# A change to a kernel

A Trainium2 kernel in Tile. Each change is traced through the code before it is run; then its result is given, and at the end why.

## The inputs

From the reference program:

~~~python
D_MODEL = 1024
BATCH = 1
SEQ = 512
DEPTH = 1
D_POOL = D_MODEL
POOL_GROUPS = 4
POOL_GROUP_DIM = D_POOL // POOL_GROUPS
POOL_WINDOWS = (2, 4, 8, 16)
D_MLSTM = D_MODEL
MLSTM_HEADS = 4
HEAD_DIM = D_MLSTM // MLSTM_HEADS
N_DIRS = 2
CONV_WIDTH = 5
CHUNK = 128
N_BRANCHES = 2
EPS = 1e-6
NEG_INIT = -1e30
SPLIT_SIZES = (D_POOL, D_POOL, D_MLSTM, D_MLSTM, D_MLSTM, D_MLSTM, D_MLSTM,
               2 * N_DIRS * MLSTM_HEADS, D_MODEL, D_MODEL)
D_IN = 2 * D_POOL + 5 * D_MLSTM + 2 * N_DIRS * MLSTM_HEADS + N_BRANCHES * D_MODEL
DEPTH_2 = 2
HEAD_DIM_2 = 64
A_Q_HEADS = 6
A_KV_HEADS = 2
WINDOW = 128
B_HEADS = 6
MOBA_BLOCK = 256
MOBA_TOPK = 3
MOBA_Q_CHUNK = 64
C_HEADS = 12
FOX_Q_BLOCK = 128
MEM_HEADS = 4
MEM_LEN = 256
EVEN_MIX = (A_Q_HEADS + B_HEADS + MEM_HEADS) * HEAD_DIM_2
ODD_MIX = (C_HEADS + MEM_HEADS) * HEAD_DIM_2
EVEN_IN = sum(EVEN_SPLIT)
ODD_IN = sum(ODD_SPLIT)
N_ALIBI = A_Q_HEADS + B_HEADS
NEG = -1e30
SCALE = HEAD_DIM_2 ** -0.5
def setup_inputs(seed=0):
    out = dict(first_inputs(seed))
    for name, value in second_inputs(seed + 1).items():
        if name != "x":
            out[name + "_2"] = value
    return out
def setup_inputs(seed=0):
    import zlib
    import numpy as np
    out = dict(_drawn_inputs(seed))
    spreads = {}
    factors = {'conv_qk_b': 8.0,
     'b_igate': 8.0,
     'e_norm_2': 8.0,
     'e_qk_norm_2': 8.0,
     'e_sinks_2': 5.937,
     'e_mem_norm_2': 8.0,
     'o_norm_2': 8.0,
     'o_qk_norm_2': 8.0,
     'o_mem_norm_2': 8.0}
    for name, (base, spread) in spreads.items():
        noise = np.random.default_rng([zlib.crc32(name.encode()), seed]).standard_normal(out[name].shape)
        drawn = base * np.exp(spread * noise) if base else spread * noise
        out[name] = __import__('jax').numpy.asarray(drawn.astype(out[name].dtype))
    for name, factor in factors.items():
        out[name] = (out[name] * factor).astype(out[name].dtype)
    return out
~~~

## The kernel

This version passes the check below. Parts that the changes do not touch are left out, as marked.

~~~python
from collections import deque
from contextlib import ExitStack
import concourse.bass as bass
import concourse.tile as tile
from concourse import mybir
F32 = mybir.dt.float32
F32R = mybir.dt.float32r
BF16 = mybir.dt.bfloat16
I32 = mybir.dt.int32
AF = mybir.ActivationFunctionType
OP = mybir.AluOpType
AX = mybir.AxisListType
T = 512
NT = 4
DM = 1024
KD = 8
WMAX = 272
# ... lines 18 to 23 left out
def blk(j):
    return slice(j * 128, j * 128 + 128)
def pack(sizes):
    where, used = {}, []
    for k, n in sorted(sizes.items(), key=lambda e: -e[1]):
        b = next((b for b, u in enumerate(used) if u + n <= 512), None)
# ... lines 30 to 35 left out
class Net:
    def __init__(self, tc, a, out, stop=None):
        self.tc, self.nc, self.a, self.out, self.stop = tc, tc.nc, a, out, stop
        self.active, self.waiting = [], deque()
        self.splits = iter(())
    def weight_list(self):
        a = self.a
        L = []
        def add(label, *pieces):
            L.append((label, pieces))
        w = a["w_in"][0]
        col = lambda m, c, n=256: m[:, c:c + n]
        add("v0", col(w, 4096), col(w, 7168, 16))
        for h in range(4):
            add(f"q{h}", col(w, 2048 + 256 * h))
            add(f"o{h}", col(w, 5120 + 256 * h))
            add(f"k{h}", col(w, 3072 + 256 * h))
            add(f"z{h}", col(w, 6144 + 256 * h))
            if h:
                add(f"v{h}", col(w, 4096 + 256 * h))
        mix = a["pool_mix_w"][0].rearrange("g c d -> (g c) d")
        u = lambda g: add(f"u{g}", col(w, 256 * g))
        za = lambda g: add(f"za{g}", col(w, 1024 + 256 * g))
        za(0), za(1), u(0), u(1)
        gb = lambda c: add(f"gb{c}", col(w, 8208 + 256 * c))
        pb = lambda c: add(f"pb{c}", col(a["w_proj_mlstm"][0], 256 * c))
        gb(0)
        add("m01", mix[0:512])
        za(2), u(2), za(3), u(3), pb(0)
        add("m23", mix[512:1024])
        for c in range(4):
            if c:
# ... lines 68 to 78 stand in the diff
                         ("c4", 1024), ("c5", 1280), ("c3", 768), ("c6", 1536), ("zm", 2816), ("z2", 2560)):
            add(label, col(w, c))
        outs(a["e_w_out_2"][0])
        mem(a["o_w_mem_kv_2"][0])
        w = a["o_w_in_2"][0]
        qk = lambda p: add(f"qk{p}", col(w, 128 * p, 128), col(w, 768 + 128 * p, 128))
        z = lambda label, c: add(label, col(w, 2572 + 256 * c))
        cv = lambda c: add(f"cv{c}", col(w, 1536 + 256 * c))
        add("cm", col(w, 2304, 268))
        cv(0), qk(0), z("z0", 0), qk(1), cv(1), qk(2), z("z1", 1), qk(3), cv(2), qk(4), qk(5)
# ... lines 89 to 126 stand in the diff
    def w(self, label):
        i = self.w_i
        assert self.wlist[i][0] == label, (self.wlist[i][0], label)
        if self.split_i != i:
            self.splits = self.w_split(i)
        for _ in self.splits:
            pass
        r = self.wt
        self.w_i = i + 1
        if i + 1 < len(self.wlist):
            self.split_i = i + 1
            self.splits = self.w_split(i + 1)
        return r
    def tick(self):
        next(self.splits, None)
        if self.waiting and len(self.active) < 3 and (not self.active or self.active[-1][1] >= 4):
            self.active.append([self.waiting.popleft(), 0])
        for ch in list(self.active):
            ch[1] += 1
            try:
                next(ch[0])
            except StopIteration:
                self.active.remove(ch)
    def drain(self):
        while self.active or self.waiting:
            self.tick()
    def chain(self, g):
        self.waiting.append(g)
    def psum(self, tag):
        tag, bufs = ("all", 8)
        return self.pp.tile([128, 512], F32, name=tag, tag=tag, bufs=bufs)
    def units_ct(self, w, x, nk=KD, k0=0):
        wh, wl = w
        xh, xl = x
        mm = self.nc.tensor.matmul
        for c in range(2):
            ps = self.psum("mm")
            for k in range(nk):
                if k == nk // 2:
                    self.tick()
                a, b = wh[:, k0 + k, blk(c)], wl[:, k0 + k, blk(c)]
                mm(ps, a, xh[:, k, :], start=(k == 0), stop=False)
                mm(ps, a, xl[:, k, :], start=False, stop=False)
# ... lines 170 to 184 stand in the diff
            for tt in range(2):
                t = 2 * tp + tt
                if t in before:
                    before[t]()
                self.mm_tc(ps[:, tt, :], w, x, t, order=order)
                if not tt:
                    self.tick()
            yield tp, ps
            self.tick()
    def units_t(self, w, x, n=256, order=range(KD), before={}):
        for t in range(NT):
            if t in before:
                before[t]()
            ps = self.psum("att")[:, :n]
            self.mm_tc(ps, w, x, t, n=n, order=order)
            yield t, ps
            self.tick()
    def split(self, h, l, src):
        self.nc.scalar.copy(h, src)
        self.nc.vector.tensor_sub(l, src, h.bitcast(F32))
    def rstd(self, pool, ss, n, cols, name):
        r = pool.tile([128, cols], F32, name=name, bufs=3)
        g = self.nc.gpsimd
        g.tensor_scalar(r, ss, 1.0 / n, EPS, op0=OP.mult, op1=OP.add)
        g.tensor_tensor(r, r, self.mhalf[:, :cols], op=OP.pow)
        return r
    def load_g(self, pool, ap, bufs=1):
        g = pool.tile([128, DM], F32, name="gb", bufs=bufs)
        self.nc.sync.dma_start(g, bcast_rows(ap, 0, [[1, DM]]))
        return g
    def norm_a(self, pool, src, gb):
        nc = self.nc
        ss = pool.tile([128, 1], F32, name="ss", bufs=2)
        self.sumsq(pool, src, ss)
        r = self.rstd(pool, ss, DM, 1, "xr")
        xn = pool.tile([128, DM], F32, name="xn", bufs=2)
        nc.vector.scalar_tensor_tensor(xn, src, r, gb, op0=OP.mult, op1=OP.mult)
        return xn
    def norm_b(self, xn, x, t):
        nc = self.nc
        xh, xl = x
        for hf in range(2):
            ps = self.psum("tp").rearrange("p (a b) -> p a b", a=4)
            for k in range(4):
                nc.tensor.transpose(ps[:, k, :], xn[:, blk(4 * hf + k)], self.ident)
            d = (slice(None), slice(4 * hf, 4 * hf + 4), blk(t))
# ... lines 231 to 266 left out
        ps = self.psum("tp")
# ... lines 268 to 279 left out
        self.mlstm_g = lambda c: c2[:, 8 + c:9 + c]
# ... lines 281 to 283 left out
    def layer1(self):
# ... lines 285 to 289 left out
        with tc.tile_pool(name="zz", bufs=1, reuse_waits="tile") as zp:
            hp = pool(st, "heads")
# ... lines 292 to 299 left out
            with tc.tile_pool(name="pre", bufs=1, reuse_waits="tile", side="right") as pre, tc.manual_schedule():
                self.start1(pre, hp, x)
            yb = big(pool(right, "y1T", side="right"), "yb")
# ... lines 303 to 309 left out
            with tc.tile_pool(name="pool", bufs=1, reuse_waits="tile") as pl:
                self.pool_path(pl, zp, mp, zz, x, ya, yb)
        self.hn = pool(self.top, "hn")
        self.memp = pool(self.top, "memkv")
        self.left = ExitStack()
        self.mg = big(pool(self.left, "mrg"), "m")
# ... lines 316 to 326 left out
    def start1(self, pre, hp, x):
# ... lines 328 to 350 left out
        ss = pre.tile([128, NT, 2], F32, name="ss")
        junk = pre.tile([128, DM], F32, name="junk")
        half = lambda hf: slice(512 * hf, 512 * hf + 512)
        xn, pt, ps = {}, {}, {}
# ... lines 355 to 363 left out
        def norm(t):
            r = self.rstd(pre, ss[:, t, 0:1], DM, 1, "xr")
            xn[t] = pre.tile([128, DM], F32, name="xn", bufs=2)
# ... lines 367 to 369 left out
        def turn(t):
            for hf in range(2):
                pt[t, hf] = self.psum("tp").rearrange("p (a b) -> p a b", a=4)
                for k in range(4):
                    nc.tensor.transpose(pt[t, hf][:, k, :], xn[t][:, blk(4 * hf + k)], self.ident)
# ... lines 375 to 377 left out
        def mm(t, k0, k1):
            if not k0:
                ps[t] = self.psum("mm")[:, :272]
            self.mm_tc(ps[t], w, x, t, n=272, order=range(k0, k1), first=not k0, last=k1 == KD)
        def evac(t):
            p = ps[t]
            self.split(self.vt[0][:, t, :256], self.vt[1][:, t, :256], p[:, :256])
            nc.vector.tensor_copy(gc[:, t, :].rearrange("p (k d h) -> p k d h", k=2, d=2)[:, :, :, 0:4],
                                  p[:, 256:272].rearrange("p (d k h) -> p k d h", d=2, k=2))
# ... lines 387 to 425 left out
    def gates(self, hp, gc):
# ... lines 427 to 433 left out
        ps = self.psum("tp")
        for t in range(NT):
            nc.tensor.transpose(ps[:, blk(t)], gc[:, t, :], self.ident)
# ... lines 437 to 439 left out
        nc.vector.scalar_tensor_tensor(e[HI], f, -1.0, f, op0=OP.mult, op1=OP.max)
        nc.scalar.activation(e[HI], e[HI], AF.Exp, scale=-1.0)
        nc.scalar.activation(e[HI], e[HI], AF.Ln, bias=1.0)
        nc.vector.scalar_tensor_tensor(ls[LO], f, 0.0, e[HI], op0=OP.min, op1=OP.subtract)
        fw, bw = slice(0, 4), slice(32, 36)
        rev = lambda t: t[bw, ::-1]
        nc.vector.tensor_tensor_scan(F[fw], e[fw], ls[fw], 0.0, op0=OP.mult, op1=OP.add)
        nc.vector.tensor_tensor_scan(rev(F), e[bw], rev(ls), 0.0, op0=OP.mult, op1=OP.add)
# ... lines 448 to 451 left out
        self.mscr = self.tc.dram_tile([64, T], F32, name="mscr")
        nc.sync.dma_start(self.mscr, M[LO])
        nc.vector.tensor_add(F[LO], F[LO], M[LO])
        nc.scalar.activation(F[LO], F[LO], AF.Exp, scale=-1.0)
        for _ in range(8):
            yield
        ps = self.psum("tp").rearrange("p (a b c) -> p a b c", a=2, b=4)
        for t in range(NT):
            nc.tensor.transpose(ps[:, 0, t, :], g[LO, blk(t)], self.ident[:64, :64])
            nc.tensor.transpose(ps[:, 1, t, :], F[LO, blk(t)], self.ident[:64, :64])
        cc = hp.tile([128, 2, 4, 64], F32, name="ccol")
# ... lines 463 to 465 left out
    def conv_silu(self, hp, ps, ch, dst, c):
        nc = self.nc
        qp = self.qpad[c]
        nc.scalar.copy(qp[:, 2:T + 2], ps)
        acc = hp.tile([128, T], F32, name="acc", bufs=2)
        nc.scalar.activation(acc, ps, AF.Identity, scale=self.conv_w(2, ch), bias=self.conv_b(ch))
        for j in (0, 1, 3, 4):
            nc.vector.scalar_tensor_tensor(acc, qp[:, j:j + T], self.conv_w(j, ch), acc, op0=OP.mult, op1=OP.add)
        th = qp[:, 2:T + 2]
        nc.scalar.activation(th, acc, AF.Tanh, scale=0.5)
        nc.vector.scalar_tensor_tensor(acc, th, 1.0, acc, op0=OP.add, op1=OP.mult)
        self.split(dst[0][:, c, :], dst[1][:, c, :], acc)
    def head_units(self, hp, h, x, yb):
        nc = self.nc
        pair = lambda n: (hp.tile([128, 2, T], F32R, name=n + "h"), hp.tile([128, 2, T], F32R, name=n + "l"))
# ... lines 481 to 497 stand in the diff
                s = slice(2 * tp, 2 * tp + 2)
                self.split(self.vt[0][:, s, :256], self.vt[1][:, s, :256], ps)
    def mlstm(self, hp, h, q, k, G, yb):
        nc = self.nc
        mm = nc.tensor.matmul
        vh, vl = self.vt
        mb = hp.tile([128, 2, T], F32, name="mb", bufs=1)
        nc.sync.dma_start(mb, bcast_rows(self.mscr, h * T, [[32 * T, 2], [1, T]]))
        pH, pL = [], []
        for i in range(NT):
            ps = self.psum("att")
            for kt in range(2):
                mm(ps, k[0][:, kt, blk(i)], q[0][:, kt, :], start=(kt == 0), stop=False)
                mm(ps, k[0][:, kt, blk(i)], q[1][:, kt, :], start=False, stop=False)
                mm(ps, k[1][:, kt, blk(i)], q[0][:, kt, :], start=False, stop=(kt == 1))
            nf, nb = T - 128 * i, 128 * (i + 1)
            dd = hp.tile([128, 640], F32, name="dd", bufs=2)
            nc.scalar.activation(dd[:, :nf], mb[:, 0, 128 * i:], AF.Exp, scale=-1.0, bias=self.ccol(i, 0, h))
            nc.scalar.activation(dd[:, nf:], mb[:, 1, :nb], AF.Exp, scale=-1.0, bias=self.ccol(i, 1, h))
# ... lines 517 to 520 left out
            nc.vector.scalar_tensor_tensor(dd[:, :nf], ps[:, 128 * i:], 1.0 / 64, dd[:, :nf], op0=OP.mult, op1=OP.mult)
            nc.vector.scalar_tensor_tensor(dd[:, nf:], ps[:, :nb], 1.0 / 64, dd[:, nf:], op0=OP.mult, op1=OP.mult)
            h_ = hp.tile([128, 640], F32R, name=f"pH{i}")
            l_ = hp.tile([128, 640], F32R, name=f"pL{i}")
            self.split(h_, l_, dd)
# ... lines 526 to 530 left out
        for j in range(NT):
            po = []
            for d in range(2):
                p = self.psum("att")
                ii = range(j + 1) if d == 0 else range(j, NT)
                for i in ii:
                    c = 128 * (j - i) if d == 0 else T - 128 * i + 128 * j
                    cs = slice(c, c + 128)
                    mm(p[:, :258], pH[i][:, cs], vh[:, i, :], start=(i == ii[0]), stop=False)
                    mm(p[:, :258], pH[i][:, cs], vl[:, i, :], start=False, stop=False)
                    mm(p[:, :258], pL[i][:, cs], vh[:, i, :], start=False, stop=(i == ii[-1]))
                po.append(p)
            with self.tc.high_priority(offset=150):
                dn = hp.tile([128, 2], F32, name="dn", bufs=2)
                for d in range(2):
                    den = po[d][:, 256:257]
                    nc.vector.tensor_scalar(dn[:, d:d + 1], den, -1.0, self.encol(j, d, h), op0=OP.mult, op1=OP.max)
                    nc.vector.tensor_tensor(dn[:, d:d + 1], dn[:, d:d + 1], den, op=OP.max)
                nc.vector.reciprocal(dn, dn)
                hb = hp.tile([128, 256], F32, name="hb", bufs=4)
                hbs[j] = hb
                nc.scalar.activation(hb, po[0][:, :256], AF.Copy, scale=dn[:, 0:1])
                nc.vector.scalar_tensor_tensor(hb, po[1][:, :256], dn[:, 1:2], hb, op0=OP.mult, op1=OP.add)
                ss = hp.tile([128, 1], F32, name="hss", bufs=2)
# ... lines 555 to 561 stand in the diff
            yield
        pt = [self.psum("tp") for _ in range(2)]
        for j in range(NT):
            for c in range(2):
                nc.tensor.transpose(pt[c][:, blk(j)], hbs[j][:, blk(c)], self.ident)
            if j % 2:
# ... lines 568 to 576 stand in the diff
        for c, ps in self.units_ct(self.w(f"za{g}"), x):
            nc.scalar.activation(zz[:, c, :], ps, AF.Tanh, scale=0.5)
            nc.vector.scalar_tensor_tensor(zz[:, c, :], zz[:, c, :], 1.0, ps, op0=OP.add, op1=OP.mult)
        return zz
    def u_units(self, pl, g, x):
        nc = self.nc
        w = POOL_WINDOWS[g]
        r = (pl.tile([128, 2, T], F32R, name="plh", bufs=2), pl.tile([128, 2, T], F32R, name="pll", bufs=2))
        for c, ps in self.units_ct(self.w(f"u{g}"), x):
            u = pl.tile([128, 544], F32, name="u", bufs=2)
            nc.gpsimd.memset(u[:, 0:16], 0.0)
            nc.gpsimd.memset(u[:, 528:544], 0.0)
            nc.scalar.copy(u[:, 16:528], ps)
            s = pl.tile([128, 544], F32, name="s1", bufs=2)
            nc.vector.tensor_add(s[:, 1:544], u[:, 0:543], u[:, 1:544])
            lo, hi, step = 1, 544, 1
            while 2 * step < w:
                n = pl.tile([128, 544], F32, name="s2", bufs=2)
# ... lines 595 to 598 left out
            nc.vector.scalar_tensor_tensor(u[:, 16:528], s[:, 16:528], 1.0 / w, u[:, 16:528],
                                           op0=OP.mult, op1=OP.subtract)
            self.split(r[0][:, c, :], r[1][:, c, :], u[:, 16:528])
        return r
    def mix_units(self, w, g, pooled, zz, ya):
        nc = self.nc
        for c, ps in self.units_ct(w, pooled, nk=2, k0=2 * (g % 2)):
            z, ct = zz[:, c, :], 2 * g + c
            nc.vector.scalar_tensor_tensor(z, ps, self.pool_s(ct), z, op0=OP.mult, op1=OP.mult)
            self.split(ya[0][:, ct, :], ya[1][:, ct, :], z)
    def pool_path(self, pl, zp, mp, zz, x, ya, yb):
        nc = self.nc
        self.edge = edge = pl.tile([128, 4, 16], F32, name="edge")
        nc.gpsimd.memset(edge, 1.0)
        for g, w in enumerate(POOL_WINDOWS):
            for t in range(w // 2):
                nc.gpsimd.memset(edge[:, g, t:t + 1], w / (t + w // 2))
            for t in range(T - w // 2 + 1, T):
                nc.gpsimd.memset(edge[:, g, 16 - (T - t):17 - (T - t)], w / (T - t + w // 2))
        p = [self.u_units(pl, g, x) for g in range(2)]
# ... lines 619 to 623 left out
        for g in (2, 3):
            zz.append(self.za_units(zp, g, x))
            p.append(self.u_units(pl, g, x))
        self.m1 = self.proj_units(th, 1, 0, yb)
# ... lines 628 to 630 left out
    def gate_units(self, mp, br, c, x):
        th = mp.tile([128, 2, T], F32, name="mth", bufs=2)
        for e, ps in self.units_ct(self.w(f"g{'ab'[br]}{c}"), x):
            self.nc.scalar.activation(th[:, e, :], ps, AF.Tanh, scale=0.5, bias=self.merge_b(br, 2 * c + e))
        return th
    def proj_units(self, th, br, c, y):
        for e, ps in self.units_ct(self.w(f"p{'ab'[br]}{c}"), y):
            self.nc.vector.scalar_tensor_tensor(th[:, e, :], th[:, e, :], 1.0, ps, op0=OP.add, op1=OP.mult)
        return th
    def merge_half(self, mp, br, c, x, y):
        return self.proj_units(self.gate_units(mp, br, c, x), br, c, y)
    def out1(self, pool, scr):
# ... lines 643 to 661 stand in the diff
            nc.vector.scalar_tensor_tensor(X[t], X[t], r, xr, op0=OP.mult, op1=OP.add)
# ... lines 663 to 668 stand in the diff
        self.memT = m = (pool.tile([128, KD, 256], F32R, name="memh"), pool.tile([128, KD, 256], F32R, name="meml"))
        gb = self.load_g(pool, g, bufs=3)
        def load(t):
            mt = pool.tile([128, DM], F32, name="memx", bufs=1)
            nc.sync.dma_start(mt, self.a["mem_2"][0, blk(t), :])
            return mt
        mt = load(0)
        for t in range(2):
            for _ in range(2 if t else 5):
                yield
            xn = self.norm_a(pool, mt, gb)
            if not t:
                mt = load(1)
            for _ in range(3):
                yield
            self.norm_b(xn, m, t)
# ... lines 685 to 701 stand in the diff
        na, w = ps.shape[1:]
        qn = self.hn.tile([128, 2, w], F32, name=f"qn{w}", bufs=4)
        self.head_norm_to(qn[:, :na, :], ps)
        return qn
    def head_norm_to(self, qn, ps):
        nc, pool = self.nc, self.hn
        na, w = ps.shape[1:]
        nh = w // 64
        n = na * nh
        sq = pool.tile([128, 2, 256], F32, name="sq", bufs=1)
        nc.scalar.activation(sq[:, :na, :w], ps, AF.Square)
        ss = pool.tile([128, 8], F32, name="qss", bufs=2)
        heads = lambda t: t.rearrange("p a (h d) -> p a h d", d=64)
        nc.vector.reduce_sum(ss[:, :n].rearrange("p (a h) -> p a h", a=na), heads(sq[:, :na, :w]), axis=AX.X)
        r = self.rstd(pool, ss[:, :n], 64, n, f"qr{n}")
        nc.vector.tensor_tensor(heads(qn), heads(ps),
                                r.rearrange("p (a h) -> p a h", a=na)[:, :, :, None].to_broadcast([128, na, nh, 64]),
                                op=OP.mult)
    def q_stack(self, pool, pt, g, rows=(LO, HI)):
        nc = self.nc
        r = []
        for e, src in enumerate((LO, HI)):
            hi = rows[e]
            lo = HI if hi == LO else LO
            q = pool.tile([128, T], F32R, name="qe" if e == 0 else "qo", bufs=2)
            nc.scalar.activation(q[hi], pt[src], AF.Copy, scale=g[src])
            nc.vector.scalar_tensor_tensor(q[lo], pt[src], g[src], q[hi].bitcast(F32), op0=OP.mult, op1=OP.subtract)
            r.append(q)
        return r
    def k_stack(self, pool, pt, g, nm, n=T, bufs=1):
# ... lines 732 to 735 left out
        nc.scalar.activation(ke[LO], pt[LO], AF.Copy, scale=g[LO])
        nc.scalar.activation(ko[HI], pt[HI], AF.Copy, scale=g[HI])
        nc.vector.scalar_tensor_tensor(kl[LO], pt[LO], g[LO], ke[LO].bitcast(F32), op0=OP.mult, op1=OP.subtract)
        nc.vector.scalar_tensor_tensor(kl[HI], pt[HI], g[HI], ko[HI].bitcast(F32), op0=OP.mult, op1=OP.subtract)
        nc.scalar.activation(ke[HI], pt[LO], AF.Copy, scale=g[LO])
        nc.scalar.activation(ko[LO], pt[HI], AF.Copy, scale=g[HI])
        return ke, ko, kl
    def pair_t(self, qn, c0, nt=NT):
        pt = self.psum("tp")
        for t in range(nt):
            self.nc.tensor.transpose(pt[:, blk(t)], qn[t // 2][:, t % 2, c0:c0 + 128], self.ident)
        return pt[:, :nt * 128]
    def attend(self, pool, prep, done, span, v, bias=None, sink=None, fox=False):
        nc = self.nc
        mm = nc.tensor.matmul
        yield
        with self.tc.high_priority(offset=100):
# ... lines 753 to 766 left out
        for hh in range(2):
# ... lines 768 to 770 left out
            for j in sorted(range(NT), key=lambda j: bank[j]):
                mm(view[j], q[:, blk(j)], k[:, slice(*spans[j])], start=(bank[j][1] == 0), stop=False,
                   skip_group_check=True)
            if fox:
                for j in range(NT):
                    mm(view[j][:, width[j] - 128:], self.identb, self.maskb, start=False, stop=False,
                       skip_group_check=True)
            for j in range(NT):
                mm(view[j], q[rows, blk(j)], kl[rows, slice(*spans[j])], start=False, stop=True,
                   skip_group_check=True)
# ... lines 781 to 784 left out
            if bias is None:
                for b in range(len(used)):
                    j0 = [j for j in range(NT) if bank[j][0] == b]
                    nc.vector.tensor_reduce(mn[:, j0[0]:j0[-1] + 1],
                                            ps[b][:, :used[b]].rearrange("p (a b) -> p a b", a=len(j0)),
                                            axis=AX.X, op=OP.min)
            else:
                bf = bias(hh)
            for j in range(NT):
                src = view[j]
                if bias is not None:
                    nc.vector.tensor_tensor_reduce(out=pj(j), in0=src, in1=bf(j), op0=OP.add, op1=OP.min,
                                                   scale=1.0, scalar=3e38 if sink is None else sink[hh][0],
                                                   accum_out=mn[:, j:j + 1])
                    src = pj(j)
# ... lines 800 to 810 left out
        PT = {}
        for hh in range(2):
            p = P[hh]
            pt = pool.tile([128, 1280], F32, name="PT", bufs=2)
            for b in range(len(tused)):
# ... lines 816 to 822 left out
                dst, src = pt[:, tbase[b]:tbase[b] + tused[b]], ps[:, :tused[b]]
# ... lines 824 to 840 left out
        for e, ps in self.units_ct(self.w(label), x):
# ... lines 842 to 872 left out
    def layer2(self, pool, x, cm):
# ... lines 874 to 895 left out
        for p in range(2):
            self.chain(self.mem_pair(pool, p, cm, 5, 4))
# ... lines 898 to 900 left out
        for tp, ps in self.units_tc(self.w("c2"), x):
            nc.scalar.copy(av[:, 2 * tp:2 * tp + 2, :], ps[:, :, 0:128])
            bq.append(self.head_norm(ps[:, :, 128:256]))
# ... lines 904 to 923 left out
        for p in range(3):
            self.chain(swa(p))
# ... lines 926 to 929 left out
        self.chain(moba(0, (bq, 0), (c4, 0), bv))
        for tp, ps in self.units_tc(self.w("c5"), x):
            nc.scalar.copy(bv[0][:, 2 * tp:2 * tp + 2, :], ps[:, :, 128:256])
            c5.append(self.head_norm(ps[:, :, 0:128]))
        c3 = self.qk_units("c3", x)
        self.chain(moba(1, (c3, 0), (c4, 128), bv))
        self.chain(moba(2, (c3, 128), (c5, 0), bv))
        bv[1], bv[2] = vt(), vt()
        for tp, ps in self.units_tc(self.w("c6"), x):
            for p in range(2):
# ... lines 940 to 946 stand in the diff
        fb = pool.tile([128, 1], F32, name="fb")
        nc.sync.dma_start(fb[0:12, :], a["o_b_f_2"][0].rearrange("(h o) -> h o", o=1))
        yield
        yield
        ps = self.psum("tp")
        for t in range(NT):
            nc.tensor.transpose(ps[0:12, blk(t)], cfc[:, t, :], self.ident)
        w = pool.tile([128, 1280], F32, name="p", bufs=3)
        f, e = w[0:12, 0:512], w[0:12, 512:1024]
        cs = pool.tile([128, 1280], F32, name="p", bufs=3)[0:12, :512]
        nc.vector.tensor_scalar_add(f, ps[0:12], fb[0:12])
        nc.vector.scalar_tensor_tensor(e, f, -1.0, f, op0=OP.mult, op1=OP.max)
        nc.scalar.activation(e, e, AF.Exp, scale=-1.0)
        nc.scalar.activation(e, e, AF.Ln, bias=1.0)
        nc.vector.scalar_tensor_tensor(f, f, 0.0, e, op0=OP.min, op1=OP.subtract)
        nc.gpsimd.memset(e, 1.0)
        nc.vector.tensor_tensor_scan(cs, e, f, 0.0, op0=OP.mult, op1=OP.add)
        self.cscr = self.tc.dram_tile([12, T], F32, name="cscr")
        nc.sync.dma_start(self.cscr, cs)
    def layer3(self, pool, x, cm, cfc):
        nc, a = self.nc, self.a
        self.chain(self.fox_gates(pool, cfc))
        for p in range(2):
            self.chain(self.mem_pair(pool, p, cm, 9, 8))
        cvs = {}
        def cv(c):
            ts = [pool.tile([128, NT, 128], F32, name="cv", bufs=3) for _ in range(2)]
            for tp, ps in self.units_tc(self.w(f"cv{c}"), x):
                for e in range(2):
                    nc.scalar.copy(ts[e][:, 2 * tp:2 * tp + 2, :], ps[:, :, blk(e)])
            cvs[2 * c], cvs[2 * c + 1] = ts
        def fox(p):
            c = self.qk_units(f"qk{p}", x)
            cb = pool.tile([128, 2, T], F32, name="cb", bufs=2)
            nc.sync.dma_start(cb, bcast_rows(self.cscr, 2 * p * T, [[T, 2], [1, T]]))
            def prep():
                q = self.q_stack(pool, self.pair_t(c, 0), self.qgain(6))
                k = self.k_stack(pool, self.pair_t(c, 128), self.gain(7), "c", bufs=2)
                return [(q[hh], k[hh], k[2], (LO, HI)[hh]) for hh in range(2)]
            self.chain(self.attend(pool, prep, self.result(p), lambda j: (0, j * 128 + 128),
                                   lambda hh, i: cvs[p][:, i, hh * 64:hh * 64 + 64],
                                   bias=lambda hh: (lambda j: cb[:, hh, 0:128 * j + 128]), fox=True))
        cv(0), fox(0)
        self.gates_z("z0", 0, x)
        fox(1), cv(1), fox(2)
        self.gates_z("z1", 2, x)
# ... lines 993 to 1032 stand in the diff
            top.enter_context(self.tc.manual_schedule(engines={mybir.EngineType.PE}))
            self.body()
    def body(self):
        tc, nc, a = self.tc, self.nc, self.a
        pool = lambda name, **kw: self.top.enter_context(tc.tile_pool(name=name, bufs=1, reuse_waits="tile", **kw))
        scope = lambda name: tc.tile_pool(name=name, bufs=1, reuse_waits="tile")
        self.cp = pool("const")
        self.wp = pool("w")
        self.pp = pool("ps", space=bass.MemoryType.PSUM)
        self.weight_list()
        self.consts()
        self.layer1()
        scr = [tc.dram_tile([T, DM], F32, name=f"xscr{i}") for i in range(2)]
        xp = pool("xT", side="right")
        xT = lambda: (xp.tile([128, KD, T], F32R, name="xh"), xp.tile([128, KD, T], F32R, name="xl"))
        with scope("out1") as pl:
            self.chain(self.mem_prep(pl, a["e_mem_norm_2"]))
            X = self.out1(pl, scr[0])
            self.drain()
            if self.stop == 1:
                self.dump(X)
            else:
                x = xT()
                turns = self.boundary(pl, X, x)
                w = self.w("cm")
                cm = [self.head_norm(ps) for _, ps in self.units_tc(w, x, before=turns)]
        self.left.close()
        if self.stop == 1:
            return
        self.yp = pool("y")
        yt = lambda: (self.yp.tile([128, KD, T], F32R, name="yh"), self.yp.tile([128, KD, T], F32R, name="yl"))
        self.Z, self.R = {}, {}
        self.y = yt()
        with scope("att2") as pl:
            self.layer2(pl, x, cm)
        with scope("out2") as pl:
            self.chain(self.mem_prep(pl, a["o_mem_norm_2"]))
            X = [pl.tile([128, DM], F32, name=f"X{t}") for t in range(NT)]
            self.xn, self.gb = {}, self.load_g(pl, a["o_norm_2"], bufs=3)
            def after(t):
                if t < 2:
                    self.xn[t] = self.norm_a(pl, X[t], self.gb)
            self.out_res(X, scr[0], scr[1], after)
            self.drain()
            if self.stop == 2:
                return self.dump(X)
            x = xT()
            turns = self.boundary(pl, X, x)
            w = self.w("cm")
            cfc = self.hn.tile([128, NT, 12], F32, name="cfc")
            cm = []
            for t, ps in self.units_t(w, x, n=268, before=turns):
                nc.vector.tensor_copy(cfc[:, t, :], ps[:, 0:12])
                if t % 2 == 0:
                    cm.append(self.hn.tile([128, 2, 256], F32, name="qn256", bufs=4))
                self.head_norm_to(cm[-1][:, t % 2:t % 2 + 1, :], ps[:, None, 12:268])
        self.y = yt()
        with scope("att3") as pl:
            self.layer3(pl, x, cm, cfc)
        with scope("out3") as pl:
            self.out_res([pl.tile([128, DM], F32, name=f"X{t}") for t in range(NT)], scr[1], self.out[0])
    def dump(self, X):
        for t in range(NT):
            self.nc.sync.dma_start(self.out[0, blk(t), :], X[t])
_INS = ["x", "norm_pre_g", "w_in", "conv_qk_w", "conv_qk_b", "b_igate", "b_fgate", "pool_mix_w", "pool_scale",
        "mlstm_norm_g", "w_proj_pool", "w_proj_mlstm", "b_merge", "w_out", "norm_post_g", "mem_2", "e_norm_2",
        "e_w_in_2", "e_qk_norm_2", "e_sinks_2", "e_mem_norm_2", "e_w_mem_kv_2", "e_w_out_2", "o_norm_2", "o_w_in_2",
        "o_qk_norm_2", "o_b_f_2", "o_mem_norm_2", "o_w_mem_kv_2", "o_w_out_2"]
def kernel(**inputs):
# ... lines 1102 to 1106 left out
    for name in _INS:
        arr = np.ascontiguousarray(inputs[name])
        arrays[f"in_{name}_dram"] = arr
        aps[name] = nc.dram_tensor(f"in_{name}_dram", arr.shape, mybir.dt.from_np(arr.dtype), kind="ExternalInput").ap()
    out = nc.dram_tensor("out_0_dram", (1, T, DM), F32, kind="ExternalOutput").ap()
# ... lines 1112 to 1115 left out
~~~

## The check

Each version is built for the chip and then run in the instruction-level simulator with its race detector on. The run must end, and the outputs must be finite and agree with the reference within bounds. A version can fail by a data race, a semaphore race, a deadlock, NaN or inf, wrong values, a read of memory that it has not written, or a refusal by the build. The simulator fills memory that was never written with NaN and refuses most reads of bytes that still belong to an earlier tile. Tile gives a tile its slot at its first write; tiles of one tag take their slots in the order in which the code first writes them, while other ready work may be reordered; a deadlock over slots is found when the kernel is built.

## Change 1, to the kernel above

~~~diff
--- before.py
+++ after.py
@@ -68,11 +68,12 @@
                 gb(c), pb(c)
             add(f"ga{c}", col(w, 7184 + 256 * c))
             add(f"pa{c}", col(a["w_proj_pool"][0], 256 * c))
-        outs = lambda m: [add(f"out{c}", col(m, 256 * c)) for c in range(4)]
+        wide = lambda label, m, r, c: add(label, m[512 * r:512 * r + 512, 512 * c:512 * c + 512])
+        outs = lambda m: [wide(f"out{c}{r}", m, r, c) for c in range(2) for r in range(2)]
         outs(a["w_out"][0])
         def mem(m):
-            add("mk", col(m, 0))
-            add("mv", col(m, 256))
+            for r in range(2):
+                wide(f"mem{r}", m, r, 0)
         mem(a["e_w_mem_kv_2"][0])
         w = a["e_w_in_2"][0]
         for label, c in (("cm", 1792), ("c0", 0), ("c1", 256), ("c2", 512), ("z0", 2048), ("z1", 2304),
@@ -89,38 +90,46 @@
         z("zm", 3), z("z2", 2)
         outs(a["o_w_out_2"][0])
         self.wlist = L
-        self.halves = [(i, h) for i, (_, p) in enumerate(L) for h in range(p[0].shape[0] // 512)]
+        self.halves = [(i, h) for i in range(len(L)) for h in range(self.w_shape(i)[0])]
         self.w32 = {}
         self.dma_i = self.w_i = 0
         self.split_i = -1
+    def w_shape(self, i):
+        p = self.wlist[i][1]
+        n = sum(ap.shape[1] for ap in p)
+        kt = p[0].shape[0] // 128
+        return (2, 2, n) if n == 512 else (kt // 4, 4, n)
     def w_dma(self):
         if self.dma_i == len(self.halves):
             return
         i, h = self.halves[self.dma_i]
         self.dma_i += 1
-        t = self.wp.tile([128, 4, WMAX], F32, name="w32", bufs=3)
+        _, kt, n = self.w_shape(i)
+        t = self.wp.tile([128, 4 * WMAX], F32, name="w32", bufs=3)
+        t = t[:, :kt * n].rearrange("p (k c) -> p k c", k=kt)
         c = 0
         for ap in self.wlist[i][1]:
-            n = ap.shape[1]
-            self.nc.sync.dma_start(t[:, :, c:c + n], ap[h * 512:(h + 1) * 512].rearrange("(k p) c -> p k c", p=128))
-            c += n
+            w = ap.shape[1]
+            r = slice(h * kt * 128, (h + 1) * kt * 128)
+            self.nc.sync.dma_start(t[:, :, c:c + w], ap[r].rearrange("(k p) c -> p k c", p=128))
+            c += w
         self.w32[i, h] = t
     def w_split(self, i, pool=(0, 0, 0, 0)):
         nc = self.nc
-        pieces = self.wlist[i][1]
-        n = sum(p.shape[1] for p in pieces)
-        wh = self.wp.tile([128, KD, WMAX], F32R, name="wh", bufs=2)
-        wl = self.wp.tile([128, KD, WMAX], F32R, name="wl", bufs=2)
-        self.wt = wh, wl
-        for h in range(pieces[0].shape[0] // 512):
+        nh, kt, n = self.w_shape(i)
+        tile_ = lambda name: self.wp.tile([128, KD * WMAX], F32R, name=name, bufs=2)[:, :nh * kt * n].rearrange(
+            "p (k c) -> p k c", c=n)
+        wh, wl = self.wt = tile_("wh"), tile_("wl")
+        for h in range(nh):
             if (i, h) not in self.w32:
                 self.w_dma()
             t = self.w32.pop((i, h))
             for q in range(2):
-                src = t[:, 2 * q:2 * q + 2, :n]
-                s = slice(4 * h + 2 * q, 4 * h + 2 * q + 2)
-                nc.scalar.copy(wh[:, s, :n], src)
-                (nc.gpsimd if pool[2 * h + q] else nc.vector).tensor_sub(wl[:, s, :n], src, wh[:, s, :n].bitcast(F32))
+                m = kt // 2
+                src = t[:, m * q:m * q + m, :]
+                s = slice(kt * h + m * q, kt * h + m * q + m)
+                nc.scalar.copy(wh[:, s, :], src)
+                (nc.gpsimd if pool[2 * h + q] else nc.vector).tensor_sub(wl[:, s, :], src, wh[:, s, :].bitcast(F32))
                 if q:
                     self.w_dma()
                 yield
@@ -170,15 +179,16 @@
                 mm(ps, b, xh[:, k, :], start=False, stop=(k == nk - 1))
             yield c, ps
             self.tick()
-    def mm_tc(self, ps, w, x, t, n=256, order=range(KD), first=True, last=True):
+    def mm_tc(self, ps, w, x, t, n=256, order=range(KD), first=True, last=True, k0=0):
         wh, wl = w
         xh, xl = x
         mm = self.nc.tensor.matmul
         for i, k in enumerate(order):
             end = last and i == len(order) - 1
-            mm(ps, xh[:, k, blk(t)], wh[:, k, :n], start=(first and i == 0), stop=False, skip_group_check=True)
-            mm(ps, xh[:, k, blk(t)], wl[:, k, :n], start=False, stop=False, skip_group_check=True)
-            mm(ps, xl[:, k, blk(t)], wh[:, k, :n], start=False, stop=end, skip_group_check=True)
+            a, b = xh[:, k, blk(t)], xl[:, k, blk(t)]
+            mm(ps, a, wh[:, k - k0, :n], start=(first and i == 0), stop=False, skip_group_check=True)
+            mm(ps, a, wl[:, k - k0, :n], start=False, stop=False, skip_group_check=True)
+            mm(ps, b, wh[:, k - k0, :n], start=False, stop=end, skip_group_check=True)
     def units_tc(self, w, x, nt=NT, order=range(KD), before={}, tag="mm"):
         for tp in range(nt // 2):
             ps = self.psum(tag).rearrange("p (a b) -> p a b", a=2)
@@ -481,17 +491,16 @@
         q, k = pair("q"), pair("k")
         for c, ps in self.units_ct(self.w(f"q{h}"), x):
             self.conv_silu(hp, ps, 2 * h + c, q, c)
-        G = hp.tile([128, NT, 256], F32, name="G", bufs=2)
-        for tp, ps in self.units_tc(self.w(f"o{h}"), x):
-            nc.scalar.activation(G[:, 2 * tp:2 * tp + 2, :], ps, AF.Tanh, scale=0.5)
+        G = hp.tile([128, 2, T], F32, name="G", bufs=2)
+        for c, ps in self.units_ct(self.w(f"o{h}"), x):
+            nc.scalar.activation(G[:, c, :], ps, AF.Tanh, scale=0.5)
         for c, ps in self.units_ct(self.w(f"k{h}"), x):
             self.conv_silu(hp, ps, 8 + 2 * h + c, k, c)
-        for tp, ps in self.units_tc(self.w(f"z{h}"), x):
-            s = slice(2 * tp, 2 * tp + 2)
-            tz = hp.tile([128, 2, 256], F32, name="tz", bufs=1)
+        for c, ps in self.units_ct(self.w(f"z{h}"), x):
+            tz = hp.tile([128, T], F32, name="tz", bufs=1)
             nc.scalar.activation(tz, ps, AF.Tanh, scale=0.5)
             nc.vector.scalar_tensor_tensor(tz, tz, 1.0, ps, op0=OP.add, op1=OP.mult)
-            nc.vector.scalar_tensor_tensor(G[:, s, :], G[:, s, :], 1.0, tz, op0=OP.add, op1=OP.mult)
+            nc.vector.scalar_tensor_tensor(G[:, c, :], G[:, c, :], 1.0, tz, op0=OP.add, op1=OP.mult)
         self.chain(self.mlstm(hp, h, q, k, G, yb))
         if h:
             for tp, ps in self.units_tc(self.w(f"v{h}"), x):
@@ -555,7 +564,7 @@
                 sq = hp.tile([128, 256], F32, name="hsq", bufs=1)
                 nc.scalar.activation(sq, hb, AF.Square, accum_out=ss)
                 r = self.rstd(hp, ss, 256, 1, "hr")
-                nc.vector.scalar_tensor_tensor(hb, hb, r, G[:, j, :], op0=OP.mult, op1=OP.mult)
+                nc.scalar.activation(hb, hb, AF.Copy, scale=r)
             yield
         if h < 3:
             yield
@@ -568,9 +577,9 @@
                 yield
         for c in range(2):
             ct = 2 * h + c
-            nc.scalar.activation(yb[0][:, ct, :], pt[c], AF.Copy, scale=self.mlstm_g(ct))
-            nc.vector.scalar_tensor_tensor(yb[1][:, ct, :], pt[c], self.mlstm_g(ct), yb[0][:, ct, :].bitcast(F32),
-                                           op0=OP.mult, op1=OP.subtract)
+            y = G[:, c, :]
+            nc.vector.scalar_tensor_tensor(y, pt[c], self.mlstm_g(ct), y, op0=OP.mult, op1=OP.mult)
+            self.split(yb[0][:, ct, :], yb[1][:, ct, :], y)
     def za_units(self, zp, g, x):
         nc = self.nc
         zz = zp.tile([128, 2, T], F32, name="zz", bufs=2)
@@ -643,19 +652,17 @@
         nc, a = self.nc, self.a
         gb = self.load_g(pool, a["norm_post_g"], bufs=3)
         X = [pool.tile([128, DM], F32, name=f"X{t}") for t in range(NT)]
-        ssp = pool.tile([128, NT, 4], F32, name="ssp")
+        ssp = pool.tile([128, NT, 2], F32, name="ssp")
+        self.gb = self.load_g(pool, a["e_norm_2"], bufs=3)
+        self.xn = {}
         def evac(c, t, ps):
-            cs = slice(256 * c, 256 * c + 256)
+            cs = slice(512 * c, 512 * c + 512)
             nc.vector.tensor_mul(X[t][:, cs], ps, gb[:, cs])
             self.sumsq(pool, ps, ssp[:, t, c:c + 1])
-        self.out_start(self.mg, (0, 1, 2, 3, 4, 5))
-        self.out_units(evac, self.mg, (6, 7))
-        self.gb = self.load_g(pool, a["e_norm_2"], bufs=3)
-        self.xn = {}
-        for t, ps in self.units_t(self.w("out3"), self.mg):
-            evac(3, t, ps)
+            if not c:
+                return
             ss = pool.tile([128, 1], F32, name="oss", bufs=2)
-            nc.vector.reduce_sum(ss, ssp[:, t, :], axis=AX.X)
+            nc.vector.tensor_add(ss, ssp[:, t, 0:1], ssp[:, t, 1:2])
             r = self.rstd(pool, ss, DM, 1, "or")
             xr = pool.tile([128, DM], F32, name="xres", bufs=2)
             nc.sync.dma_start(xr, a["x"][0, blk(t), :])
@@ -663,6 +670,8 @@
             nc.sync.dma_start(scr[blk(t), :], X[t])
             if t < 2:
                 self.xn[t] = self.norm_a(pool, X[t], self.gb)
+        self.out_start(self.mg, (4, 5))
+        self.out_units(evac, self.mg, (6, 7))
         return X
     def mem_prep(self, pool, g):
         nc = self.nc
@@ -685,17 +694,25 @@
     def boundary(self, pool, X, x):
         nc = self.nc
         m = self.memT
-        w = self.w("mk")
-        for _, ps in self.units_tc(w, m, nt=2):
-            self.mem_kn = self.head_norm(ps)
         def turn(t):
             self.norm_b(self.xn.pop(t), x, t)
             if t + 2 < NT:
                 self.xn[t + 2] = self.norm_a(pool, X[t + 2], self.gb)
-        w = self.w("mv")
-        for _, ps in self.units_tc(w, m, nt=2, before={1: lambda: turn(0)}):
-            self.mem_v = self.memp.tile([128, 2, 256], F32, name="memv")
-            nc.scalar.copy(self.mem_v, ps)
+        ps = [self.psum("mm") for _ in range(2)]
+        w = self.w("mem0")
+        for t in range(2):
+            self.mm_tc(ps[t], w, m, t, n=512, order=range(4), last=False)
+            self.tick()
+        self.mem_kn = self.hn.tile([128, 2, 256], F32, name="qn256", bufs=4)
+        self.mem_v = self.memp.tile([128, 2, 256], F32, name="memv")
+        w = self.w("mem1")
+        for t in range(2):
+            if t:
+                turn(0)
+            self.mm_tc(ps[t], w, m, t, n=512, order=range(4, 8), first=False, k0=4)
+            self.head_norm_to(self.mem_kn[:, t:t + 1, :], ps[t][:, None, 0:256])
+            nc.scalar.copy(self.mem_v[:, t, :], ps[t][:, 256:512])
+            self.tick()
         turn(1)
         return {1: lambda: turn(2), 2: lambda: turn(3)}
     def head_norm(self, ps):
@@ -940,7 +957,7 @@
                 nc.scalar.copy(bv[1 + p][:, 2 * tp:2 * tp + 2, :], ps[:, :, blk(p)])
         self.gates_z("zm", 6, x)
         self.gates_z("z2", 4, x)
-        self.out_start(self.y, (0, 1, 2, 3, 6, 7))
+        self.out_start(self.y, (6, 7))
         self.drain()
     def fox_gates(self, pool, cfc):
         nc, a = self.nc, self.a
@@ -993,40 +1010,44 @@
         fox(3), cv(2), fox(4), fox(5)
         self.gates_z("zm", 6, x)
         self.gates_z("z2", 4, x)
-        self.out_start(self.y, (0, 1, 2, 3, 6, 7))
+        self.out_start(self.y, (6, 7))
         self.drain()
     def out_res(self, X, scr_in, dst, after=None):
         nc = self.nc
         for t in range(NT):
             nc.sync.dma_start(X[t], scr_in[blk(t), :])
         def evac(c, t, ps):
-            cs = slice(256 * c, 256 * c + 256)
+            cs = slice(512 * c, 512 * c + 512)
             nc.vector.tensor_add(X[t][:, cs], X[t][:, cs], ps)
             nc.sync.dma_start(dst[blk(t), cs], X[t][:, cs])
+            if c and after:
+                after(t)
         self.out_units(evac, self.y, (4, 5))
-        for t, ps in self.units_t(self.w("out3"), self.y):
-            evac(3, t, ps)
-            if after:
-                after(t)
     def out_start(self, y, order):
-        w = self.w("out0")
-        ps = [self.psum("att").rearrange("p (a b) -> p a b", a=2) for _ in range(2)]
+        self.out0 = ps = [self.psum("att") for _ in range(NT)]
+        w = self.w("out00")
         for t in range(NT):
-            self.mm_tc(ps[t // 2][:, t % 2, :], w, y, t, order=order, first=(t % 2 == 0), last=False)
+            self.mm_tc(ps[t], w, y, t, n=512, order=range(4), last=False)
             self.tick()
-        self.out0 = w, ps
+        self.w0 = w = self.w("out01")
+        for t in range(NT):
+            self.mm_tc(ps[t], w, y, t, n=512, order=order, first=False, last=False, k0=4)
+            self.tick()
     def out_units(self, evac, y, order):
-        w, ps = self.out0
-        for tp in range(2):
-            for tt in range(2):
-                self.mm_tc(ps[tp][:, tt, :], w, y, 2 * tp + tt, order=order, first=False)
+        for t, ps in enumerate(self.out0):
+            self.mm_tc(ps, self.w0, y, t, n=512, order=order, first=False, k0=4)
+            evac(0, t, ps)
             self.tick()
-            for tt in range(2):
-                evac(0, 2 * tp + tt, ps[tp][:, tt, :])
-        for c in range(1, 3):
-            for tp, ps in self.units_tc(self.w(f"out{c}"), y):
-                for tt in range(2):
-                    evac(c, 2 * tp + tt, ps[:, tt, :])
+        pss = [self.psum("att") for _ in range(NT)]
+        w = self.w("out10")
+        for t, ps in enumerate(pss):
+            self.mm_tc(ps, w, y, t, n=512, order=range(4), last=False)
+            self.tick()
+        w = self.w("out11")
+        for t, ps in enumerate(pss):
+            self.mm_tc(ps, w, y, t, n=512, order=range(4, 8), first=False, k0=4)
+            evac(1, t, ps)
+            self.tick()
     def build(self):
         with ExitStack() as top:
             self.top = top
~~~

### Trace

1. Hunks in order.
- `weight_list`: output and memory weights become 512×512 `wide` pieces, labelled `out{c}{r}` and `mem{r}`.
- `w_shape`, `w_dma`, `w_split`: tags `w32`, `wh`, `wl` become flat tiles viewed as (k, n). Byte sizes are unchanged.
- `mm_tc`: new weight offset `k0`.
- `head_units`: `G` becomes [128,2,T], channel-major. `o` and `z` go through `units_ct`, and `tz` becomes [128,T].
- `mlstm`: the `hb` scale moves to ScalarE. The gate is applied after the transpose, in place in `G`, then split into `yb`.
- `out1`: `ssp` has 2 columns, the tail moves into `evac`, and `self.gb` loads earlier.
- `boundary`: two PSUM tiles are held across `mem0` and `mem1`. `mem_kn` is allocated directly under tag `qn256`.
- `layer2`, `layer3`: `out_start(self.y, (6, 7))`.
- `out_res`, `out_start`, `out_units`: four PSUM tiles of 512 columns (tag `all`, 8 banks) are held from `out_start` until `out_units`.

2. Do the weight views fit? Wide: `(2, 2, 512)`, so `w32` uses 1024 of 4×272 = 1088 columns and `wh` uses 2048 of 2176. `v0`: n = 272 and kt = 8 give (2,4,272), exactly 1088 and 2176. `m01`: 512 rows and n = 256 give (1,4,256). `cm` with n = 268 gives (2,4,268). In the wide split m = 1 and s = 2h+q runs 0,1,2,3, with source rows h×256 to h×256+255. All four k slices are written, and each view lies inside its tile.

3. Is each contraction complete, with the right weight rows? `out00` holds rows 0–511, columns 0–511, used with `order=range(4)` and k0 = 0. `out01` holds rows 512–1023, used with k0 = 4. Layer 1 runs (4,5) then (6,7), giving weight indices 0,1 then 2,3. Layers 2 and 3 run (6,7) then (4,5). `out10` and `out11` cover k 0–3 and 4–7 for columns 512–1023. List order c outer, r inner yields out00, out01, out10, out11, which matches the calls. Each bank gets `start=True` only at `first and i == 0` of its own first call, and 512 fp32 columns fill one bank, the limit in the Trainium skill, "PSUM — Partial Sum Buffer". Eight k tiles reach every output.

4. Does holding `self.w0` overwrite a live slot? `wh` has 2 slots. out01 is held while out10 is split into the slot of out00, whose readers were all issued before `self.w("out01")`. out11 takes the slot of out01, and its generator starts at `self.w("out10")`, after the loop that last reads `self.w0`. No weight slot waits on a later matmul.

5. Memory projection. Columns 0–255 are K and 256–511 are V, as `col(m, 0)` and `col(m, 256)` were. `ps[t][:, None, 0:256]` gives na = 1, w = 256, n = 4, the same shape as the `cm` call in `body`. Both halves t = 0,1 of `mem_kn` and `mem_v` are written. Two banks are held while `turn(0)` takes two more, and the chains were drained before `boundary`. Four of eight banks are in use, and the `qn256` allocation count stays at one.

6. mLSTM gate. `units_ct` yields [channel 128, T], so `G[:, c, :]` has the layout of `pt[c]`, the transposed `hb`. The product hb·r·G·g is the same, with G applied after the transpose. The `scalar_tensor_tensor` has one PSUM tensor input, one SBUF input and a pointer scalar, which is legal. `AF.Copy` with a pointer scale matches the form `scale=dn[:, 0:1]` printed above it. `G` is now read in the last segment of the chain. With `bufs=2`, head h+2 first writes G after `q{h+2}`. Chain h takes about nine ticks plus whatever the left-out lines add, and head h+1 offers 4 ticks for each of five weights, so the read is traced well before that write. Lines 526–530 are left out.

7. `out1` tail. `ssp[:, t, 0]` is written at c = 0 and `ssp[:, t, 1]` at c = 1, before the `tensor_add`. The `gb` tag has 3 slots: `norm_post_g`, `e_norm_2` and the `mem_prep` gain, still three tiles. `sumsq` now sees 512 columns. Its body is left out, but `norm_a` passes it 1024 columns from the same pool. In `out_res` both column halves of `X[t]` are added before `after(t)`.

8. Are `y[:, 0..3]` written before `out_start` reads them? The old order (0,1,2,3,6,7) began with the same slices at the same place. The new code delays 6,7 by four ticks. No read moves earlier.

9. How many banks are left for the attention chains? In `layer2` and `layer3`, `out_start` is followed by `self.drain()`, and `out_units` runs only in `out_res`. Its first matmuls read `y` slices 4 and 5, which the drained chains produce. So `self.out0` stays live through the whole drain. The old code held 2 banks; the new code holds 4, from the first matmul of t = 0,1,2,3, one tick apart. That leaves 4 banks in place of 6.

10. What does one chain need? For fox, span j has width 128(j+1): 128, 256, 384, 512. `pack` places 512 in bank 0, 384+128 in bank 1 and 256 in bank 2, so three banks per head. The matmul order is all `view[j]` with `k`, then the mask, then all `view[j]` with `kl`. The first reader of any of the three banks follows the `kl` pass, so the three are live together: 4 + 3 = 7 ≤ 8. The build line `manual_schedule(engines={PE})` names TensorE, and matmuls complete in program order by the Trainium skill, "TensorE: Matmul & The Clock Gate". A cycle needs five or more non-held tiles whose readers depend on matmuls traced after the fifth tile's first write.

11. Can interleaving produce that? Up to three chains are active. A score group whose matmuls and reductions are traced in one segment frees its banks without later TensorE work. A tile held across a `yield` and finished by later matmuls would add to the count: 4 + 3 + 1 = 8 fits, and 4 + 3 + 2 = 9 does not. The printed lines of the layer 2 and layer 3 chains show no such tile. The yields and the PV accumulation of `attend` (lines 753–770, 781–784, 800–840) are left out. If `psum` rotates strictly over the 8 slots, the old pair would block the next tile after six further tiles. The notes on Tile give allocation from free slots, so the count of step 10 applies.

12. Weighing. Shapes, weight indices, accumulation flags, operand legality and first writes close in steps 2–8. The remaining exposure is a slot deadlock from four banks held through `drain()`. The printed lines bound a chain's simultaneous need at three banks against four free, since `pack` limits a head to three banks and their readers follow the `kl` matmuls directly. The riskiest new access is `self.out0 = ps = [self.psum("att") for _ in range(NT)]`, closed for the printed code by that 7-of-8 count. The forecast is a pass, with a deadlock found at build as the likeliest alternative.

Verdict before the run: it passes the check (chance of passing: 66 in 100).

### Result

The version deadlocked.

~~~text
DeadlockException: Deadlock detected!
Tile xn_7997 (needed by I-7998, InstTensorScalarPtr from kernel.py::231) is waiting for a slot of tag 'xn' (without tag= or offset=, a tile's tag is its name) of pool 'out2' (bufs=2); all of that tag's slots are held by xn_7929, xn_7969.
Tile wh_8096 (needed by I-8098, InstTensorCopy from kernel.py::131) is waiting for a slot of tag 'wh' (without tag= or offset=, a tile's tag is its name) of pool 'w' (bufs=2); all of that tag's slots are held by wh_7931, wh_8047.
Tile w32_8145 (needed by I-8146, InstDMACopy from kernel.py::114) is waiting for a slot of tag 'w32' (without tag= or offset=, a tile's tag is its name) of pool 'w' (bufs=3); all of that tag's slots are held by w32_8015, w32_8065, w32_8073.
If the tiles on a line above must be live at the same time, raise bufs= for their tag or give some of them another tag.
  line 1133, in kernel: with tile.TileContext(nc) as tc:
~~~

## Trying a fix

The first line names tag `xn` of pool `out2`, `bufs=2`. `mem_prep` writes its two `xn` tiles on its ticks 6 and 11 and transposes them on ticks 9 and 14. `out_units` gives eight ticks before `evac(1, 0, ps)`, so the new `if c and after:` writes `xn[0]` before tick 9 and `xn[1]` before tick 10: xn_7929 and xn_7969. Both stay held until `turn(0)` and `turn(1)`. xn_7997, the second memory tile, waits; its transposes precede those turns in TensorE's fixed order. The `wh` and `w32` lines follow, since the `mem0` matmuls stand behind it. The old `out3` began after ten ticks, so only `xn[0]` preceded that tile. A repair must write both memory tiles first. Calling `norm_a` after `drain()` does so without a third 4 KiB slot; `out1` has eight more ticks from `out_start`.

~~~diff
--- before.py
+++ after.py
@@ -1091,9 +1091,8 @@
             X = [pl.tile([128, DM], F32, name=f"X{t}") for t in range(NT)]
             self.xn, self.gb = {}, self.load_g(pl, a["o_norm_2"], bufs=3)
-            def after(t):
-                if t < 2:
-                    self.xn[t] = self.norm_a(pl, X[t], self.gb)
-            self.out_res(X, scr[0], scr[1], after)
+            self.out_res(X, scr[0], scr[1])
             self.drain()
+            for t in range(2):
+                self.xn[t] = self.norm_a(pl, X[t], self.gb)
             if self.stop == 2:
                 return self.dump(X)
~~~

The order of first writes becomes memory 0, memory 1, `xn[0]`, `xn[1]`. Each of the last two waits only for transposes already traced, and `turn(0)` frees a slot before `norm_a` of `X[2]`. Both column halves of `X[t]` are added by then, and no space is added. The remaining risk is a fault that this one hid: layer 3 holds four PSUM banks through its drain, with lines of `attend` left out. Layer 2 got past the same arrangement, which favours a pass. Chance of passing: 84 in 100.

The patched version passed the check.

The pass confirms that the order of `xn` writes was the fault, and shows that the four held banks and layer 3's drain build; the patched version was not run on a chip. The patch cures the cycle and gives up tracing `norm_a` of `X[0]` and `X[1]` between the last output matmuls. "A repair must write both memory tiles first" is too strong: in the old code `xn[0]` came before the second one. The condition `if c and after:` in `out_res` is now never true, since no call passes `after`.

## Why change 1 failed

The rule comes from the message and the check: tiles of one tag are first written in code order, and each waits for a free slot. TensorE keeps the traced order under `manual_schedule(engines={mybir.EngineType.PE})`, so a tile may not wait for a slot whose last reader is a transpose traced after its own. Before the change, tick 11 fell between `after(0)` and `after(1)`, and the second memory tile took the slot that the first had left at tick 9.

On a chip. The build stops while the instructions are being ordered, so no program exists and nothing reaches a chip.

The trace in hindsight. No step visited the `xn` tag. Step 7 closed `out_res` with "both column halves of `X[t]` are added before `after(t)`", a check of values only. It left open where `after(t)` now falls against the `mem_prep` chain. The printed `tick()` calls, the yields `2 if t else 5` and `range(3)`, and `name="xn", bufs=2` in `norm_a` give that order.

Step 5's "the chains were drained before `boundary`" shows only that the chain was traced, not that its tiles found slots. Step 12's "The remaining exposure is a slot deadlock from four banks held through `drain()`" is false. The message names no tile of tag `all`, and the patched version keeps the four held banks. Step 12's claim that "first writes close in steps 2–8" is false too, since none of those steps placed the first writes of `xn`.

`out1` likely escaped because 16 ticks precede the first `norm_a` in its `evac`, and `mem_prep` needs 14 if it starts on the first of them. Whether other chains are still active there rests on left-out lines.

To carry over. When a change alters the number of `tick()` calls around a chained generator, recount the tick of every allocation and last read for each tag that the chain shares with the main code. Where TensorE keeps the traced order, check at each allocation of the chain that the slots are not all held by tiles whose last TensorE reads are traced after those of the tile that waits.
